# A change to a kernel

A Trainium2 kernel in raw Bass. Each change is traced through the code before it is run; then its result is given, and at the end why.

## The inputs

From the reference program:

~~~python
D_MODEL = 1024
BATCH = 1
SEQ = 1024
DEPTH = 1
CHUNK = 64
LEFT_CHUNKS = 8
BAND = (LEFT_CHUNKS + 1) * CHUNK
ATT_HEADS = 8
ATT_HEAD_DIM = 64
ATT_WIDTH = ATT_HEADS * ATT_HEAD_DIM
MAX_REL_DIST = 128
SGU_CHUNK = 128
SGU_GROUPS = 4
SGU_WIDTH = 512
SGU_GROUP_DIM = SGU_WIDTH // SGU_GROUPS
N_BRANCHES = 2
IN_WIDTH = 3 * ATT_WIDTH + 2 * SGU_WIDTH + N_BRANCHES * D_MODEL
D_FF = -(-(8 * D_MODEL) // (3 * 256)) * 256
EPS = 1e-6
_first_inputs = first_inputs
_narrow_inputs = first_inputs
D_PLE = 256
M_HEADS = 4
M_HEAD_DIM = 128
M_WIDTH = M_HEADS * M_HEAD_DIM
M_CONV = 5
M_CHUNK = 64
N_GATE = 4 * M_HEADS
A_HEADS = 8
A_KV_HEADS = 2
A_HEAD_DIM = 64
A_WIDTH = A_HEADS * A_HEAD_DIM
A_KV_WIDTH = A_KV_HEADS * A_HEAD_DIM
A_GROUP = A_HEADS // A_KV_HEADS
WINDOW = 128
A_BLOCK = 128
MIX_WIDTH = M_WIDTH + A_WIDTH
IN_WIDTH_2 = 4 * M_WIDTH + N_GATE + A_WIDTH + 2 * A_KV_WIDTH
D_FF_2 = ((-(-8 * D_MODEL // 3) + 255) // 256) * 256
ALPHA = (2 * DEPTH) ** 0.25
KW = 16
def setup_inputs(seed=0):
    out = dict(first_inputs(seed))
    for name, value in second_inputs(seed + 1).items():
        if name != "x":
            out[name + "_2"] = value
    for name, value in third_inputs(seed + 2).items():
        if name != "x":
            out[name + "_3"] = value
    return out
def setup_inputs(seed=0):
    import zlib
    import numpy as np
    out = dict(_drawn_inputs(seed))
    spreads = {}
    factors = {'conv_b_2': 35.832}
    for name, (base, spread) in spreads.items():
        noise = np.random.default_rng([zlib.crc32(name.encode()), seed]).standard_normal(out[name].shape)
        drawn = base * np.exp(spread * noise) if base else spread * noise
        out[name] = __import__('jax').numpy.asarray(drawn.astype(out[name].dtype))
    for name, factor in factors.items():
        out[name] = (out[name] * factor).astype(out[name].dtype)
    return out
~~~

## The kernel

This version passes the check below. Parts that the changes do not touch are left out, as marked.

~~~python
from contextlib import ExitStack, contextmanager
import numpy as np
import concourse.bass as bass
from concourse import mybir
F32 = mybir.dt.float32
F32R = mybir.dt.float32r
ALU = mybir.AluOpType
ACT = mybir.ActivationFunctionType
P = 128
TOK = 1024
HALF = 512
D = 1024
KT = D // P
TT = TOK // P
# ... lines 15 to 19 left out
        self.q_t, self.k_t, self.v_tok, self.v_t, self.scores = q_t, k_t, v_tok, v_t, scores
        self.probs, self.probs_t, self.total, self.bias = probs, probs_t, total, bias
class Turns:
    def __init__(self, engine):
        self.engine, self.base, self.per, self.reg, self.start = engine, {}, {}, None, {}
        self.turn = self.block = 0
    def count(self, name):
        n = self.base.get(name, 0)
        return n if self.reg is None or not self.per.get(name) else self.reg * self.per[name] + n
    def next(self, name):
        self.base[name] = self.base.get(name, 0) + 1
        return self.count(name)
    def some(self, name):
        return self.base.get(name, 0) > 0
    @contextmanager
    def loop(self, times, **per):
        first, turn, block = dict(self.base), self.turn, self.block
        with self.engine.Fori(0, times) as i:
            self.reg, self.per = i, per
            yield i
        self.reg, self.per = None, {}
        for name in {*self.base, *first}:
            grown = self.base.get(name, 0) - first.get(name, 0)
            assert grown == per.get(name, 0), (name, grown, per.get(name, 0))
            self.base[name] = first.get(name, 0) + grown * times
        assert (self.turn - turn) % 2 == 0 and (self.block - block) % 2 == 0
class Chain:
    def __init__(self, engine, sem):
        self.engine, self.sem, self.n, self.waited = engine, sem, 0, 0
    def link(self, instruction):
        instruction.then_inc(self.sem, 1)
        self.n += 1
        return instruction
    def sync(self):
        if self.n > self.waited:
            self.engine.wait_ge(self.sem, self.n)
            self.waited = self.n
# ... lines 57 to 73 left out
TAPS = 5
# ... lines 75 to 78 left out
HEADS = 8
HEAD_PAIRS = HEADS // 2
SGU_TILES = 4
CONV_TILES = 4
CONV_TAPS = 31
# ... lines 84 to 90 stand in the diff
def keys_2(p):
    first, last = max(0, p - 1), min(TT - 1, p + 1)
    return first * P, (last + 1 - first) * P, (first - p + 1) * P
BIAS_3 = [(0, 512, 0), (0, 512, 512)] + [((p - 2) * P, 576, 1024) for p in range(2, 6)] \
    + [(512, 512, 1600), (512, 512, 2112)]
N_BIAS_3 = 2624
def keys_3(p):
    return BIAS_3[p]
def mixer_program(nc, x_t, blocks, n_blocks, params, consts, bias_1, bias_2, bias_3, sgu_rows, sgu_w, p_t,
                  out_t):
    with ExitStack() as ctx:
        def at(name, kib, shape, dtype=F32):
            return nc.alloc_sbuf_tensor_at(name, shape, dtype, offset=RESERVED + int(kib * 1024))
        ctx.enter_context(nc.sbuf_tensor("arena", [P, 52 * 1024 - 256], F32))
# ... lines 105 to 112 left out
        ident = at("ident", 202.125, [P, P])
        mean_w = at("mean_w", 202.625, [P, P])
        small = at("small", 203.125, [P, 64])
        square = at("square", 180, [P, 2, TOK])
        rstd = at("rstd", 188, [P, TOK])
        normed = at("normed", 192, [P, 2, TOK])
        next_sum = at("next_sum", 24, [P, TOK])
        out_rows = at("out_rows", 24, [P, KT, TOK])
        def attention_buffers(base, kib, probs_kib, bias_kib, bias_width):
# ... lines 122 to 129 stand in the diff
        att_lo = at("att_lo", 136, [P, 4, TOK], F32R)
        u_t = at("u_t", 88, [P, SGU_TILES, TOK])
        vs_t = at("vs_t", 152, [P, 2, TOK])
# ... lines 133 to 170 left out
        wts = at("wts", 152.625, [P, 3, TT + 1, P])
        h_tok = at("h_tok", 124, [P, TT, P])
        mix_t = at("mix_t", 178.1875, [P, TOK])
# ... lines 174 to 182 stand in the diff
        ple = at("ple", 144, [P, KT, TOK])
        ple_gate = at("ple_gate", 120, [P, 2, TOK])
        glu_par = at("glu_par", 203.375, [P, 2, GLU_PAR])
        pair_par = at("pair_par", 203.6875, [P, 6])
# ... lines 187 to 190 left out
        c_lo = at("c_lo", 136.5, [P, CONV_TILES, TOK], F32R)
        c_hi = at("c_hi", 152.5, [P, CONV_TILES, TOK], F32R)
        z_conv = [at(f"z_conv{j}", kib, [P, TOK])[:, :] for j, kib in enumerate((168.5, 172.5, 192, 196))]
# ... lines 194 to 203 stand in the diff
        hi_split, w_split, w_used = sem("hi_split"), sem("w_split"), sem("w_used")
        acc_full = [sem("acc_full0"), sem("acc_full1")]
        acc_free = [sem("acc_free0"), sem("acc_free1")]
# ... lines 207 to 209 left out
        rows_ready, hi_ready, lo_ready = sem("rows_ready"), sem("hi_ready"), sem("lo_ready")
        squared, square_used = sem("squared"), sem("square_used")
        sum_ready, centred = sem("sum_ready"), sem("centred")
        exp_done, p_ready = sem("exp_done"), sem("p_ready")
        turned_full, turned_copied, pv_done = sem("turned_full"), sem("turned_copied"), sem("pv_done")
# ... lines 215 to 222 left out
        v_chain, s_chain = sem("v_chain"), sem("s_chain")
        def col(name, k=0):
            return par[:, COL[name] + k:COL[name] + k + 1]
        block = ctx.enter_context(nc.Block())
        def claim(e, t):
            s = t.turn % 2
            if t.some(f"acc{s}"):
                e.wait_ge(acc_free[s], t.count(f"acc{s}"))
            return s
        def await_acc(e, t):
            s = t.turn % 2
            e.wait_ge(acc_full[s], t.next(f"acc{s}"))
            t.turn += 1
            return s
        def pass_acc(t, turns=1):
            for _ in range(turns):
                t.next(f"acc{t.turn % 2}")
                t.turn += 1
# ... lines 241 to 243 left out
        def take_block(pe, t):
            pe.wait_ge(w_split, t.next("block"))
            t.block += 1
            return (t.block - 1) % 2
        def take_turn(pe, t):
            t.next(f"acc{t.turn % 2}")
            t.turn += 1
        def product(pe, t, pieces, fresh, parts_from=None):
# ... lines 252 to 263 left out
            ins.then_inc(acc_full[s], 1)
# ... lines 265 to 272 left out
        def turn_tiles(pe, t, source):
# ... lines 274 to 276 left out
            ins.then_inc(acc_full[s], 1)
# ... lines 278 to 284 left out
        def sum_squares(pe, t, tiles=KT, weights=None):
# ... lines 286 to 319 left out
        def inverse_root(act, ch, out, source, eps, scale=1.0):
            ch.link(act.activation(out, source, ACT.Ln, bias=col(eps), scale=scale))
            ch.sync()
            return act.activation(out, out, ACT.Exp, scale=-0.5)
# ... lines 324 to 335 left out
        def norm_scalar(act, t, ch, mode, centre=False, rows=False, eps="eps6", beta=None,
# ... lines 337 to 346 left out
            elif not summed:
# ... lines 348 to 350 left out
                first = not rows and not t.some("acc0")
# ... lines 352 to 381 left out
        def sum_tiles(dve, t, ch, centre, rows):
            for k in range(KT + 1):
                if rows and k < KT:
                    s = await_acc(dve, t)
                    dve.tensor_tensor(h[:, k, :], h[:, k, :], acc[s], ALU.add).then_inc(acc_free[s], 1)
# ... lines 387 to 389 left out
                if not centre:
                    dve.wait_ge(squared, t.next("squared"))
# ... lines 392 to 410 left out
        def sum_next_square(dve, t, j):
            dve.wait_ge(squared, t.next("squared"))
# ... lines 413 to 417 left out
            if j == KT - 1:
                dve.tensor_tensor(rstd[:, :], old, square[:, j % 2, :], ALU.add).then_inc(sum_ready, 1)
            else:
                dve.tensor_tensor(next_sum[:, :], old, square[:, j % 2, :], ALU.add).then_inc(square_used, 1)
                t.next("square_used")
        def norm_vector(dve, t, ch, mode, gain, centre=False, rows=False, summed=False):
            if not summed:
                sum_tiles(dve, t, ch, centre, rows)
            if centre:
                s = await_acc(dve, t)
# ... lines 428 to 436 left out
            for k in range(KT + 1):
                if k < KT:
                    if k >= 2 and mode == "hold":
                        dve.wait_ge(hi_ready, t.next("hi_ready"))
# ... lines 441 to 443 left out
                    dve.scalar_tensor_tensor(out=row, in0=h[:, k, :], scalar=col(gain, k), in1=rstd[:, :],
                                             op0=ALU.mult, op1=ALU.mult).then_inc(rows_ready, 1)
# ... lines 446 to 449 left out
            if mode == "hold":
                t.next("hi_ready")
                dve.wait_ge(hi_ready, t.next("hi_ready"))
        def expect_parts(t, n):
            before = t.base.get("lo_ready", 0)
            for _ in range(n):
                t.next("hi_ready")
                t.next("lo_ready")
            return before
        def await_parts(pe, t, n):
            for _ in range(n):
                t.next("hi_ready")
# ... lines 462 to 564 stand in the diff
                dve.tensor_tensor(h[:, j, :], h[:, j, :], acc[s], ALU.add).then_inc(acc_free[s], 1)
        def projections_tensor(pe, t):
            feature_block(pe, t)
            turn_tiles(pe, t, band.v_t)
            feature_block(pe, t)
            await_all_taken(pe, t)
        def qkv_scalar(act, t, a):
            for dst, scale in ((a.v_t[:, :], 1.0), (a.q_t[:, :], 0.125),
                               (a.v_tok[:, :, :].rearrange("p a b -> p (a b)"), 1.0), (a.k_t[:, :], 1.0)):
                s = await_acc(act, t)
# ... lines 575 to 581 stand in the diff
                    t.next("hi_ready")
# ... lines 583 to 597 stand in the diff
                ch.reset()
        def att1_vector(dve, t, ch):
            ch.reset()
            with t.loop(2, acc0=20, acc1=20, exp_done=32, bias_in=2, hi_ready=2, lo_ready=2) as i:
                for q in range(2):
                    pass_acc(t, 4)
                    dve.wait_ge(bias_in, t.next("bias_in") * 16)
                    att_vector(dve, t, ch, band, keys_1)
# ... lines 606 to 609 left out
        def sgu_tensor(pe, t):
# ... lines 611 to 621 left out
            for g in range(SGU_TILES):
# ... lines 623 to 626 left out
                ins.then_inc(acc_full[s], 1)
# ... lines 628 to 630 left out
        def sgu_scalar(act, t, ch):
            act.wait_ge(lo_ready, t.count("lo_ready"))
            act.dma_start(sgu_par[:, :, :], sgu_rows.rearrange("r n -> (r n)").partition_broadcast(P)).then_inc(sgu_in, 16)
            for pair in range(2):
                for q in range(2):
                    s = await_acc(act, t)
                    act.activation(vs_t[:, q, :], acc[s], ACT.Gelu_apprx_tanh).then_inc(acc_free[s], 1)
                for j in (2 * pair, 2 * pair + 1):
                    s = await_acc(act, t)
# ... lines 640 to 642 left out
            act.activation(small[:, 24:32], small[:, 32:48].rearrange("p (n two) -> p n two", two=2)[:, :, 1],
                           ACT.Sqrt, bias=col("eps6")).then_inc(std_ready, 1)
            for j in range(SGU_TILES):
                s = await_acc(act, t)
                act.activation(u_t[:, j, :], acc[s], ACT.Gelu_apprx_tanh).then_inc(acc_free[s], 1)
            for g in range(SGU_TILES):
                pass_acc(t)
                act.wait_ge(rows_ready, t.next("rows_ready"))
# ... lines 651 to 810 left out
        def conv_inputs(act, t):
            for part in range(2):
                s = await_acc(act, t)
                act.activation(conv_in[:, part, 4:TOK + 4], acc[s], ACT.Copy).then_inc(acc_free[s], 1)
        def gates_scalar(act, t, ch):
            act.dma_start(masks[:, :, :], consts[:, 2 * P:4 * P].rearrange("p (a b) -> p a b", b=P)).then_inc(mask_in, 16)
            s = await_acc(act, t)
            act.activation(gate_rows[:, :], acc[s], ACT.Identity, bias=col("gate_b")).then_inc(acc_free[s], 1)
# ... lines 819 to 821 left out
            act.activation(soft[:, :], soft[:, :], ACT.Ln, bias=1.0).then_inc(soft_ready, 1)
            t.next("soft_ready")
            conv_inputs(act, t)
            s = await_acc(act, t)
# ... lines 826 to 828 left out
            s = await_acc(act, t)
            act.activation(g_all[:, :, :].rearrange("p a b -> p (a b)"), acc[s][:, 0:HALF], ACT.Copy,
                           scale=float(D)).then_inc(acc_free[s], 1)
            ch.sync()
        def gates_vector(dve, t, ch):
# ... lines 834 to 857 left out
            dve.tensor_scalar(m_rows[:, :], m_rows[:, :], -1.0, None, ALU.mult).then_inc(rows_done, 1)
# ... lines 859 to 871 left out
            for n in range(TT):
                back = TT - 1 - n
                if n:
                    g = g_all[:, n - 1, 0:4].unsqueeze(1).to_broadcast([P, n, 4])
                    ch.link(dve.tensor_tensor(a_col[:, 0, n, 0:n, :], a_col[:, 0, n - 1, 0:n, :], g, ALU.add))
                    g = g_all[:, back + 1, 32:36].unsqueeze(1).to_broadcast([P, n, 4])
                    ch.link(dve.tensor_tensor(a_col[:, 1, back, back + 1:TT, :], a_col[:, 1, back + 1, back + 1:TT, :],
                                              g, ALU.add))
                ch.link(dve.tensor_copy(a_col[:, 0, n, n, :], c_col[:, n, 0:4]))
                ch.link(dve.tensor_copy(a_col[:, 1, back, back, :], c_col[:, back, 32:36]))
                ch.sync()
            ch.link(dve.memset(conv_in[:, :, 0:4], 0.0))
            ch.link(dve.memset(conv_in[:, :, TOK + 4:TOK + 8], 0.0))
# ... lines 885 to 891 stand in the diff
                feature_block(pe, t)
                await_parts(pe, t, 1)
                row_block(pe, t, [(mix_hi[:, :], mix_lo[:, :])])
            feature_block(pe, t)
            feature_block(pe, t)
            s = t.turn % 2
            pe.wait_ge(acc_free[s], t.count(f"acc{s}"))
            if t.some("num"):
# ... lines 900 to 907 left out
            for way in range(2):
# ... lines 909 to 912 left out
                ins.then_inc(acc_full[s], 1)
# ... lines 914 to 917 left out
            def score(i):
                s = claim(pe, t)
                for j in range(TT):
                    ins = pe.matmul(acc[s][:, j * P:(j + 1) * P], conv_out[:, 1, j * P:(j + 1) * P],
                                    conv_out[:, 0, i * P:(i + 1) * P], start=True, stop=True)
                ins.then_inc(acc_full[s], 1)
                t.next(f"acc{s}")
                t.turn += 1
# ... lines 926 to 948 left out
        def head_scalar(act, t, ch, rows):
# ... lines 950 to 952 left out
            def conv_silu(part):
                act.wait_ge(conv_summed, t.next("conv_summed"))
                act.activation(conv_out[:, part, :], conv_out[:, part, :], ACT.Silu,
                               bias=head_par[:, TAPS + part * (TAPS + 1):TAPS + 1 + part * (TAPS + 1)])\
# ... lines 957 to 960 left out
            s = await_acc(act, t)
            act.activation(vm_t[:, :], acc[s], ACT.Copy).then_inc(acc_free[s], 1)
            conv_silu(1)
            s = await_acc(act, t)
            act.activation(o_gate[:, :], acc[s], ACT.Sigmoid).then_inc(acc_free[s], 1)
            act.wait_ge(num_full, t.next("num"))
            act.activation(v_one[:, :, 0:P], NUM[0].rearrange("p (a b) -> p a b", b=P), ACT.Copy).then_inc(num_free, 1)
# ... lines 968 to 970 left out
            for i in range(TT):
# ... lines 972 to 975 left out
                for way, tiles in enumerate((range(i), range(i + 1, TT))):
                    for j in tiles:
                        ins = act.activation(wts[:, i % 3, j + way, :], r_all[:, way, i * P:(i + 1) * P], ACT.Exp,
                                             bias=a_head[:, way, i, j:j + 1])
# ... lines 980 to 982 left out
            act.activation(stats[:, 32:40], stats[:, 16:32].rearrange("p (n two) -> p n two", two=2)[:, :, 1], ACT.Sqrt,
                           bias=col("eps6")).then_inc(soft_ready, 1)
# ... lines 985 to 990 left out
        def head_vector(dve, t, ch, head, rows):
# ... lines 992 to 1046 left out
            def take_sums(i):
# ... lines 1048 to 1058 left out
                dve.scalar_tensor_tensor(out=h_tok[:, i, :], in0=num[:, HALF:HALF + P], scalar=stats[:, 3:4],
                                         in1=h_tok[:, i, :], op0=ALU.mult, op1=ALU.add).then_inc(num_free, 1)
# ... lines 1061 to 1081 left out
            dve.tensor_tensor(h_tok[:, :, :], h_tok[:, :, :], stats[:, 32:40].unsqueeze(2).to_broadcast([P, TT, P]),
                              ALU.mult).then_inc(h_ready, 1)
            dve.wait_ge(num_full, t.next("num"))
            dve.scalar_tensor_tensor(out=mix_t[:, :], in0=NUM[0], scalar=head_par[:, HEAD_PAR - 1:HEAD_PAR],
                                     in1=o_gate[:, :], op0=ALU.mult, op1=ALU.mult).then_inc(num_free, 1)
# ... lines 1087 to 1104 left out
        def window_tensor(pe, t):
# ... lines 1106 to 1109 left out
            turn_tiles(pe, t, local.v_t)
            feature_block(pe, t)
            for n in range(HEAD_PAIRS):
                if n:
                    await_parts(pe, t, 1)
                    row_block(pe, t, [(att2_hi[:, :], att2_lo[:, :])])
                await_all_taken(pe, t)
                att_tensor(pe, t, local, keys_2, next_block=n < HEAD_PAIRS - 1)
# ... lines 1118 to 1126 stand in the diff
            pass_acc(t, KT)
            act.wait_ge(lo_ready, t.count("lo_ready"))
            for dst in (local.v_t[:, :], local.k_t[:, :], local.v_tok[:, :, :].rearrange("p a b -> p (a b)")):
                s = await_acc(act, t)
                act.activation(dst, acc[s], ACT.Copy).then_inc(acc_free[s], 1)
            for n in range(HEAD_PAIRS):
                act.dma_start(local.bias[:, :, 0:3 * P], bias_2[n]).then_inc(bias_in, 16)
                s = await_acc(act, t)
                act.activation(local.q_t[:, :], acc[s], ACT.Copy, scale=0.125).then_inc(acc_free[s], 1)
# ... lines 1136 to 1142 left out
            ch.link(dve.tensor_scalar(small[:, 40:48], par[:, COL["sink"]:COL["sink"] + 8], -1.0, None, ALU.mult))
# ... lines 1144 to 1157 left out
        def ple_scalar(act, t, ch):
# ... lines 1159 to 1164 left out
            for n in range(KT):
                s = await_acc(act, t)
                act.activation(ple[:, n, :], acc[s], ACT.Copy).then_inc(acc_free[s], 1)
            act.wait_ge(lo_ready, t.count("lo_ready"))
            def gates(first):
                for q in range(2):
                    if not first:
                        act.wait_ge(ple_used, t.next("ple_used"))
                    s = await_acc(act, t)
# ... lines 1174 to 1177 left out
        def ple_vector(dve, t, ch):
# ... lines 1179 to 1184 left out
            with t.loop(KT // 2, acc0=1, acc1=1) as i:
                for q in range(2):
# ... lines 1187 to 1194 left out
                    dve.tensor_tensor(row, row, ple_gate[:, q, :], ALU.add).then_inc(ple_used, 1)
# ... lines 1196 to 1267 left out
        def group_sums(pe, t, squares_of):
            pe.wait_ge(group_in, 16)
            pe.wait_ge(squared, t.next("squared"))
            s = claim(pe, t)
            for half in range(2):
                c = slice(half * HALF, (half + 1) * HALF)
                ins = pe.matmul(acc[s][:, c], group_w[:, :], squares_of[:, c], start=True, stop=True)
            ins.then_inc(acc_full[s], 1)
            take_turn(pe, t)
        def conv_scalar(act, t, ch):
            act.dma_start(group_w[:, :], consts[:, 4 * P:5 * P]).then_inc(group_in, 16)
            pass_acc(t)
            for k in range(CONV_TILES):
                if k < CONV_TILES - 1:
                    act.wait_ge(centred, t.next("centred"))
                else:
                    act.wait_ge(acc_free[(t.turn - 1) % 2], t.count(f"acc{(t.turn - 1) % 2}"))
                squares(act, t, k, conv_sum[:, k, :])
            t.next("square_used")
            s = await_acc(act, t)
            inverse_root(act, ch, rstd[:, :], acc[s], "eps6", 2.0).then_inc(acc_free[s], 1)
            for k in range(CONV_TILES):
                row = conv_sum[:, k, :]
                act.wait_ge(rows_ready, t.next("rows_ready"))
# ... lines 1292 to 1295 left out
            def square_group(g):
                act.activation(square3[:, g % 3, :], y_conv[:, g, :], ACT.Square).then_inc(squared, 1)
            for g in range(CONV_TILES):
                s = await_acc(act, t)
                act.activation(y_conv[:, g, :], acc[s], ACT.Identity, bias=col("pw_b", g)).then_inc(acc_free[s], 1)
# ... lines 1301 to 1305 left out
            for g in range(CONV_TILES):
                s = await_acc(act, t)
                inverse_root(act, ch, square3[:, g % 3, :], acc[s], "eps6").then_inc(acc_free[s], 1)
                act.wait_ge(rows_ready, t.next("rows_ready"))
# ... lines 1310 to 1315 left out
        def gate_group(dve, ch, t, y, root, gain, z):
            ch.link(dve.scalar_tensor_tensor(out=y, in0=y, scalar=gain, in1=root, op0=ALU.mult, op1=ALU.mult))
            ch.sync()
            dve.tensor_tensor(y, y, z, ALU.mult).then_inc(rows_ready, 1)
        def conv_vector(dve, t, ch):
# ... lines 1321 to 1324 left out
            s = await_acc(dve, t)
# ... lines 1326 to 1332 left out
            for k in range(CONV_TILES + 1):
                if k < CONV_TILES:
                    row = conv_sum[:, k, :]
                    dve.scalar_tensor_tensor(out=row, in0=row, scalar=col("cln_g", k), in1=rstd[:, :],
                                             op0=ALU.mult, op1=ALU.mult).then_inc(rows_ready, 1)
# ... lines 1338 to 1340 left out
            for g in range(CONV_TILES):
                s = t.turn % 2
                pass_acc(t)
                dve.wait_ge(acc_free[s], t.count(f"acc{s}"))
                gate_group(dve, ch, t, y_conv[:, g, :], square3[:, g % 3, :], col("gn_conv", g), z_conv[g])
                split_lo(dve, t, y_conv[:, g, :], c_hi[:, g, :], c_lo[:, g, :])
            add_rows(dve, t, ch)
# ... lines 1348 to 1354 stand in the diff
        def near_rows(pe, t):
            await_parts(pe, t, 1)
            row_block(pe, t, [(att2_hi[:, :], att2_lo[:, :])])
        def near_tensor(pe, t):
            feature_block(pe, t)
# ... lines 1360 to 1373 stand in the diff
                s = await_acc(act, t)
# ... lines 1375 to 1381 stand in the diff
                t.next("lo_ready")
            def project(pair, first):
                own = COL["pairs"] + pair * PAIR_PAR
                act.dma_start(local.bias[:, :, :], bias_3[bass.ds(pair, 1)].rearrange("a p s k -> p (a s) k"))\
                    .then_inc(bias_in, 16)
                ch.link(act.activation(pair_par[:, 0:4], par[:, bass.ds(own, 4)], ACT.Copy))
                ch.sync()
                ch.link(act.activation(pair_par[:, 5:6], pair_par[:, 0:1], ACT.Copy, scale=0.125))
                ch.sync()
                take(local.v_t[:, :], ACT.Copy)
                take(local.q_t[:, :], ACT.Identity, 0.125, pair_par[:, 5:6])
                if not first:
                    take_root()
                take(local.v_tok[:, :, :].rearrange("p a b -> p (a b)"), ACT.Copy)
                take(local.k_t[:, :], ACT.Identity, 1.0, pair_par[:, 1:2])
                if not first:
                    split_gated()
                ch.link(act.activation(pair_par[:, 4:5], par[:, bass.ds(own + 4, 1)], ACT.Copy))
# ... lines 1400 to 1418 stand in the diff
            take_root()
            split_gated()
            pass_acc(t, KT)
        def near_vector(dve, t, ch):
            def gated_outputs():
                t.next("squared")
# ... lines 1425 to 1431 stand in the diff
            att_vector(dve, t, ch, local, keys_3)
            ch.reset()
            with t.loop(HEAD_PAIRS - 1, acc0=15, acc1=15, exp_done=16, bias_in=1, squared=1, hi_ready=1, lo_ready=1):
# ... lines 1435 to 1445 left out
        def _(sp):
# ... lines 1447 to 1454 left out
        def _(pool):
# ... lines 1456 to 1461 left out
            def split_block(slot):
                whole = raw[:, slot, :]
                hi = w_hi[:, slot, :, :].rearrange("p a b -> p (a b)")
                pool.tensor_tensor(hi, whole, nothing, ALU.add).then_inc(hi_split, 1)
# ... lines 1466 to 1479 left out
        def _(pe):
# ... lines 1481 to 1502 left out
        def _(act):
            t, ch = Turns(act), Chain(act, s_chain)
            act.dma_start(par[:, :], params).then_inc(const_in, 16)
            act.dma_start(ident[:, :], consts[:, 0:P]).then_inc(const_in, 16)
# ... lines 1507 to 1533 left out
        def _(dve):
# ... lines 1535 to 1563 left out
def ffn_blocks(w_in, w_out):
    hidden = w_in.shape[1] // 2 // P
    for i in range(hidden // 2 + 1):
        columns = [c for k in (2 * i, 2 * i + 1) if k < hidden for c in (k, hidden + k)]
        rows = row_blocks(w_out, 2 * i - 2, 2) if i else []
# ... lines 1569 to 1636 left out
def near_bias(rpb):
    table = np.full((HEADS, P, N_BIAS_3), NEG, np.float32)
    for p in (0, 1, 2, 6, 7):
        first, count, at = BIAS_3[p]
# ... lines 1641 to 1725 left out
~~~

## The check

Each version is built for the chip and then run in the instruction-level simulator with its race detector on. The run must end, and the outputs must be finite and agree with the reference within bounds. A version can fail by a data race, a semaphore race, a deadlock, NaN or inf, wrong values, a read of memory that it has not written, or a refusal by the build. The simulator fills memory that was never written with NaN and refuses most reads of bytes that still belong to an earlier tile.

## Change 1, to the kernel above

~~~diff
--- before.py
+++ after.py
@@ -84,7 +84,6 @@
 REACH = CONV_TAPS // 2
 GLU_PAR = CONV_TAPS + 3
 PAIR_PAR = 5
-UNITS = [(side, p) for side in range(2) for p in range(TT)]
 def keys_1(p):
     first = max(0, p - 4)
     return first * P, (p + 1 - first) * P, ATT_BIAS_1 - (p + 1 - first) * P
@@ -122,8 +121,9 @@
             return Buffers(
                 q_t=at(base + "q_t", kib, [P, TOK]), k_t=at(base + "k_t", kib + 4, [P, TOK]),
                 v_tok=at(base + "v_tok", kib + 8, [P, TT, P]), v_t=at(base + "v_t", kib + 12, [P, TOK]),
-                scores=at(base + "scores", kib + 12, [P, 2, 640]), probs_t=at(base + "probs_t", kib + 17, [P, 2, 5, P]),
-                total=at(base + "att_sum", kib + 22, [P, TOK]), probs=at(base + "probs", probs_kib, [P, 3, 640]),
+                scores=at(base + "scores", kib + 12, [P, 2, 640]),
+                probs_t=at(base + "probs_t", kib + 17, [P, 2, 2, 5, P]),
+                total=at(base + "att_sum", kib + 27, [P, TOK]), probs=at(base + "probs", probs_kib, [P, 2, 2, 640]),
                 bias=at(base + "bias", bias_kib, [P, 2, bias_width]))
         band = attention_buffers("band_", 88, 152, 190, ATT_BIAS_1)
         att_hi = at("att_hi", 120, [P, 4, TOK], F32R)
@@ -174,9 +174,9 @@
         mix_hi = at("mix_hi", 174.1875, [P, TOK], F32R)
         mix_lo = at("mix_lo", 120, [P, TOK], F32R)
         stats = at("stats", 194, [P, 64])
-        local = attention_buffers("local_", 120, 146, 161.5, N_BIAS_3)
-        att2_hi = at("att2_hi", 153.5, [P, TOK], F32R)
-        att2_lo = at("att2_lo", 157.5, [P, TOK], F32R)
+        local = attention_buffers("local_", 120, 151, 169, N_BIAS_3)
+        att2_hi = at("att2_hi", 161, [P, TOK], F32R)
+        att2_lo = at("att2_lo", 165, [P, TOK], F32R)
         p_rows = at("p_rows", 120, [P, 2, TOK])
         p_hi = at("p_hi", 176, [P, 2, TOK], F32R)
         p_lo = at("p_lo", 184, [P, 2, TOK], F32R)
@@ -194,10 +194,11 @@
         y_conv = at("y_conv", 120, [P, CONV_TILES, TOK])
         square3 = at("square3", 180, [P, 3, TOK])
         z_att = at("z_att", 192, [P, TOK])
+        near_square = at("near_square", 196, [P, TOK])
         acc_all = ctx.enter_context(nc.psum_tensor("acc", [P, 4 * TOK], F32))
         acc = [acc_all[:, s * TOK:(s + 1) * TOK] for s in range(2)]
-        turned = acc_all[:, 2 * TOK:3 * TOK]
-        att_out = acc_all[:, 3 * TOK:4 * TOK]
+        turned = [acc_all[:, 2 * TOK + b * HALF:2 * TOK + (b + 1) * HALF] for b in range(3)]
+        att_out = acc_all[:, 2 * TOK + 3 * HALF:4 * TOK]
         def sem(name):
             return ctx.enter_context(nc.semaphore(name))
         raw_in = [sem("raw_in0"), sem("raw_in1")]
@@ -462,103 +463,134 @@
                 t.next("lo_ready")
             pe.wait_ge(lo_ready, t.count("lo_ready"))
         def att_tensor(pe, t, a, keys, next_block=True):
-            def score(n):
-                side, p = UNITS[n]
-                rows = slice(64 * side, 64 * side + 64)
+            def rows_of(side):
+                return slice(64 * side, 64 * side + 64)
+            def score(p):
                 first, count, _ = keys(p)
-                s = claim(pe, t)
+                slots = []
+                for _ in range(2):
+                    slots.append(claim(pe, t))
+                    take_turn(pe, t)
                 for c0 in range(0, count, 512):
                     c1 = min(count, c0 + 512)
-                    ins = pe.matmul(acc[s][:, c0:c1], a.q_t[rows, p * P:(p + 1) * P],
-                                    a.k_t[rows, first + c0:first + c1], start=True, stop=True)
-                ins.then_inc(acc_full[s], 1)
-                t.next(f"acc{s}")
-                t.turn += 1
-            def turn_probs(n):
-                side, p = UNITS[n]
+                    for side in range(2):
+                        ins = pe.matmul(acc[slots[side]][:, c0:c1], a.q_t[rows_of(side), p * P:(p + 1) * P],
+                                        a.k_t[rows_of(side), first + c0:first + c1], start=True, stop=True)
+                        if c1 == count:
+                            ins.then_inc(acc_full[slots[side]], 1)
+            def turn_probs(p):
                 count = keys(p)[1]
-                pe.wait_ge(p_ready, t.next("p_ready"))
-                for c in range(-(-count // P)):
+                def turn(bank, side, c, at):
                     w = min(P, count - c * P)
-                    ins = pe.transpose(turned[0:w, c * P:(c + 1) * P], a.probs[:, n % 3, c * P:c * P + w], ident[:, :])
-                ins.then_inc(turned_full, 1)
-            def weigh_values(n):
-                side, p = UNITS[n]
+                    return pe.transpose(turned[bank][0:w, at * P:(at + 1) * P],
+                                        a.probs[:, p % 2, side, c * P:c * P + w], ident[:, :])
+                for side in range(2):
+                    pe.wait_ge(p_ready, t.next("p_ready"))
+                    if p:
+                        pe.wait_ge(turned_copied, t.next("turned_copied"))
+                    for c in range(min(4, -(-count // P))):
+                        ins = turn(side, side, c, c)
+                    ins.then_inc(turned_full, 1)
+                if p and keys(p - 1)[1] > HALF:
+                    pe.wait_ge(turned_copied, t.next("turned_copied"))
+                if count > HALF:
+                    for side in range(2):
+                        ins = turn(2, side, 4, side)
+                    ins.then_inc(turned_full, 1)
+            def weigh_values(p):
                 first, count, _ = keys(p)
-                cols = slice(64 * side, 64 * side + 64)
                 tiles = -(-count // P)
+                if p == TT - 1:
+                    for _ in range(3 if count > HALF else 2):
+                        pe.wait_ge(turned_copied, t.next("turned_copied"))
                 for c in range(tiles):
                     w = min(P, count - c * P)
-                    ins = pe.matmul(att_out[cols, p * P:(p + 1) * P], a.v_tok[0:w, first // P + c, cols],
-                                    a.probs_t[0:w, n % 2, c, :], start=(c == 0), stop=(c == tiles - 1))
-                ins.then_inc(pv_done, 1)
-            for n in range(len(UNITS) + 3):
-                if n < len(UNITS):
+                    for side in range(2):
+                        ins = pe.matmul(att_out[rows_of(side), p % 4 * P:(p % 4 + 1) * P],
+                                        a.v_tok[0:w, first // P + c, rows_of(side)],
+                                        a.probs_t[0:w, p % 2, side, c, :], start=(c == 0), stop=(c == tiles - 1))
+                if p % 4 == 3:
+                    ins.then_inc(pv_done, 1)
+            for n in range(TT + 2):
+                if n < TT:
                     score(n)
-                if n == len(UNITS) and next_block:
+                if n == TT and next_block:
                     feature_block(pe, t)
-                if n >= 3:
-                    pe.wait_ge(turned_copied, t.next("turned_copied"))
-                if 2 <= n <= len(UNITS) + 1:
-                    turn_probs(n - 2)
-                if n >= 3:
-                    weigh_values(n - 3)
+                if 1 <= n <= TT:
+                    turn_probs(n - 1)
+                if n >= 2:
+                    weigh_values(n - 2)
         def att_vector(dve, t, ch, a, keys, sink=None):
-            for n in range(len(UNITS) + 1):
-                if n < len(UNITS):
-                    side, p = UNITS[n]
-                    _, count, bias_at = keys(p)
-                    s = await_acc(dve, t)
-                    seed = small[:, 60 + n % 2:61 + n % 2] if sink is None else sink(side)
-                    if sink is None:
-                        ch.link(dve.memset(seed, 3e38))
+            def take_scores(p):
+                _, count, bias_at = keys(p)
+                slots = [await_acc(dve, t) for _ in range(2)]
+                if sink is None:
+                    ch.link(dve.memset(small[:, 60:61], 3e38))
+                    ch.sync()
+                for side, s in enumerate(slots):
+                    dve.tensor_tensor_reduce(
+                        out=a.scores[:, side, 0:count], in0=acc[s][:, 0:count],
+                        in1=a.bias[:, side, bias_at:bias_at + count], scale=-1.0,
+                        scalar=small[:, 60:61] if sink is None else sink(side), op0=ALU.add, op1=ALU.min,
+                        accum_out=small[:, side:side + 1]).then_inc(acc_free[s], 1)
+            def norm_probs(p):
+                count = keys(p)[1]
+                for side in range(2):
+                    dve.wait_ge(exp_done, t.next("exp_done"))
+                    total = small[:, 2 + side:3 + side]
+                    if sink is not None:
+                        ch.link(dve.tensor_tensor(total, total, small[:, 6 + side:7 + side], ALU.add))
                         ch.sync()
-                    dve.tensor_tensor_reduce(
-                        out=a.scores[:, n % 2, 0:count], in0=acc[s][:, 0:count],
-                        in1=a.bias[:, side, bias_at:bias_at + count], scale=-1.0,
-                        scalar=seed, op0=ALU.add, op1=ALU.min,
-                        accum_out=small[:, n % 2:n % 2 + 1]).then_inc(acc_free[s], 1)
-                if n >= 1:
-                    b = (n - 1) % 2
-                    count = keys(UNITS[n - 1][1])[1]
-                    dve.wait_ge(exp_done, t.next("exp_done"))
-                    total = small[:, 2 + b:3 + b]
-                    if sink is not None:
-                        ch.link(dve.tensor_tensor(total, total, small[:, 6 + b:7 + b], ALU.add))
-                        ch.sync()
-                    ch.link(dve.reciprocal(small[:, 4 + b:5 + b], total))
+                    ch.link(dve.reciprocal(small[:, 4 + side:5 + side], total))
                     ch.sync()
-                    probs = a.probs[:, (n - 1) % 3, 0:count]
-                    dve.tensor_scalar(probs, probs, small[:, 4 + b:5 + b], None,
-                                      ALU.mult).then_inc(p_ready, 1)
-        def att_scalar(act, t, ch, a, keys, sink=None):
-            for n in range(len(UNITS) + 2):
-                if n < len(UNITS):
-                    side, p = UNITS[n]
-                    count = keys(p)[1]
-                    s = t.turn % 2
-                    pass_acc(t)
-                    act.wait_ge(acc_free[s], t.count(f"acc{s}"))
-                    if sink is not None:
-                        ch.link(act.activation(small[:, 6 + n % 2:7 + n % 2], small[:, n % 2:n % 2 + 1], ACT.Exp,
-                                               bias=sink(side)))
-                    act.activation(a.probs[:, n % 3, 0:count], a.scores[:, n % 2, 0:count], ACT.Exp, scale=-1.0,
-                                   bias=small[:, n % 2:n % 2 + 1],
-                                   accum_out=small[:, 2 + n % 2:3 + n % 2]).then_inc(exp_done, 1)
-                if n >= 2:
-                    count = keys(UNITS[n - 2][1])[1]
+                    probs = a.probs[:, p % 2, side, 0:count]
+                    dve.tensor_scalar(probs, probs, small[:, 4 + side:5 + side], None, ALU.mult).then_inc(p_ready, 1)
+            for p in range(TT + 1):
+                if p >= 1:
+                    norm_probs(p - 1)
+                if p < TT:
+                    take_scores(p)
+        def att_scalar(act, t, ch, a, keys, sink=None, bias=None):
+            def exponential(p, side):
+                count = keys(p)[1]
+                s = t.turn % 2
+                pass_acc(t)
+                act.wait_ge(acc_free[s], t.count(f"acc{s}"))
+                if sink is not None:
+                    ch.link(act.activation(small[:, 6 + side:7 + side], small[:, side:side + 1], ACT.Exp,
+                                           bias=sink(side)))
+                act.activation(a.probs[:, p % 2, side, 0:count], a.scores[:, side, 0:count], ACT.Exp,
+                               scale=-1.0, bias=small[:, side:side + 1],
+                               accum_out=small[:, 2 + side:3 + side]).then_inc(exp_done, 1)
+            def copy_turned(p):
+                count = keys(p)[1]
+                for side in range(2):
+                    full = min(4, count // P)
                     act.wait_ge(turned_full, t.next("turned_full"))
-                    if n >= 4:
-                        act.wait_ge(pv_done, t.next("pv_done"))
-                    t_full, w = count // P, count % P
-                    ins = act.activation(a.probs_t[:, n % 2, 0:t_full, :],
-                                         turned[:, 0:t_full * P].rearrange("p (c q) -> p c q", q=P), ACT.Copy)
-                    if w:
-                        ins = act.activation(a.probs_t[0:w, n % 2, t_full, :],
-                                             turned[0:w, t_full * P:(t_full + 1) * P], ACT.Copy)
-                    ins.then_inc(turned_copied, 1)
-            t.next("pv_done")
-            act.wait_ge(pv_done, t.next("pv_done"))
+                    act.activation(a.probs_t[:, p % 2, side, 0:full, :],
+                                   turned[side][:, 0:full * P].rearrange("p (c q) -> p c q", q=P), ACT.Copy)\
+                        .then_inc(turned_copied, 1)
+                if count > HALF:
+                    w = count - HALF
+                    act.wait_ge(turned_full, t.next("turned_full"))
+                    act.activation(a.probs_t[0:w, p % 2, :, 4, :],
+                                   turned[2][0:w, 0:2 * P].rearrange("p (s q) -> p s q", q=P), ACT.Copy)\
+                        .then_inc(turned_copied, 1)
+            def take_outputs(half):
+                act.wait_ge(pv_done, t.next("pv_done"))
+                if half == 0 and t.some("lo_ready"):
+                    act.wait_ge(lo_ready, t.count("lo_ready"))
+                func, offset = (ACT.Copy, 0.0) if bias is None else (ACT.Identity, bias)
+                ch.link(act.activation(a.total[:, half * HALF:(half + 1) * HALF], att_out, func, bias=offset))
+            for n in range(TT + 2):
+                if n < TT:
+                    for side in range(2):
+                        exponential(n, side)
+                if n in (5, 9):
+                    take_outputs(n // 9)
+                if 1 <= n <= TT:
+                    copy_turned(n - 1)
+            ch.sync()
         def add_rows(dve, t, ch):
             for j in range(KT):
                 s = await_acc(dve, t)
@@ -575,7 +607,7 @@
                 act.activation(dst, acc[s], ACT.Copy, scale=scale).then_inc(acc_free[s], 1)
         def att1_tensor(pe, t):
             feature_block(pe, t, parts_from=expect_parts(t, KT))
-            with t.loop(2, acc0=20, acc1=20, block=6, p_ready=32, turned_copied=32, hi_ready=2, lo_ready=2):
+            with t.loop(2, acc0=20, acc1=20, block=6, p_ready=32, turned_copied=40, hi_ready=2, lo_ready=2):
                 for _ in range(2):
                     projections_tensor(pe, t)
                     att_tensor(pe, t, band, keys_1)
@@ -583,15 +615,12 @@
                     t.next("lo_ready")
         def att1_scalar(act, t, ch):
             ch.reset()
-            with t.loop(2, acc0=20, acc1=20, turned_full=32, pv_done=32, hi_ready=2, lo_ready=2) as i:
+            with t.loop(2, acc0=20, acc1=20, turned_full=40, pv_done=4, hi_ready=2, lo_ready=2) as i:
                 for q in range(2):
                     act.dma_start(band.bias[:, :, :], bias_1[bass.ds(2 * i + q, 1)].rearrange("a p s k -> p (a s) k"))\
                         .then_inc(bias_in, 16)
                     qkv_scalar(act, t, band)
                     att_scalar(act, t, ch, band, keys_1)
-                    act.wait_ge(lo_ready, t.count("lo_ready"))
-                    ch.link(act.activation(band.total[:, :], att_out, ACT.Copy))
-                    ch.sync()
                     split_hi(act, t, band.total[:, :],
                              att_hi[:, bass.ds(2 * i + q, 1), :].rearrange("p a n -> p (a n)"))
                     t.next("lo_ready")
@@ -885,7 +914,7 @@
             ch.link(dve.memset(v_one[:, :, P:P + 1], 1.0))
             dve.wait_ge(mask_in, 16)
             ch.reset()
-        NUM = [turned, att_out]
+        NUM = [acc_all[:, 2 * TOK:3 * TOK], acc_all[:, 3 * TOK:4 * TOK]]
         def head_tensor(pe, t, rows):
             if rows:
                 feature_block(pe, t)
@@ -1118,9 +1147,6 @@
             await_parts(pe, t, 1)
             row_block(pe, t, [(att2_hi[:, :], att2_lo[:, :])])
         def take_total(act, t, ch, a, hi):
-            act.wait_ge(lo_ready, t.count("lo_ready"))
-            ch.link(act.activation(a.total[:, :], att_out, ACT.Copy))
-            ch.sync()
             split_hi(act, t, a.total[:, :], hi)
             t.next("lo_ready")
         def window_scalar(act, t, ch):
@@ -1348,7 +1374,7 @@
         def near_projections(pe, t, first):
             feature_block(pe, t)
             if not first:
-                group_sums(pe, t, square[:, 1, :])
+                group_sums(pe, t, near_square[:, :])
             turn_tiles(pe, t, local.v_t)
             feature_block(pe, t)
             feature_block(pe, t)
@@ -1360,14 +1386,14 @@
             near_projections(pe, t, True)
             await_all_taken(pe, t)
             att_tensor(pe, t, local, keys_3)
-            with t.loop(HEAD_PAIRS - 1, acc0=15, acc1=15, block=6, p_ready=16, turned_copied=16, squared=1,
+            with t.loop(HEAD_PAIRS - 1, acc0=15, acc1=15, block=6, p_ready=16, turned_copied=20, squared=1,
                         hi_ready=1, lo_ready=1):
                 near_projections(pe, t, False)
                 near_rows(pe, t)
                 await_all_taken(pe, t)
                 att_tensor(pe, t, local, keys_3)
                 skip_block(pe, t)
-            group_sums(pe, t, square[:, 1, :])
+            group_sums(pe, t, near_square[:, :])
             near_rows(pe, t)
         def near_scalar(act, t, ch):
             def take(dst, func, scale=1.0, bias=0.0):
@@ -1375,7 +1401,7 @@
                 act.activation(dst, acc[s], func, scale=scale, bias=bias).then_inc(acc_free[s], 1)
             def take_root():
                 s = await_acc(act, t)
-                inverse_root(act, ch, rstd[:, :], acc[s], "eps6").then_inc(acc_free[s], 1)
+                inverse_root(act, ch, near_square[:, :], acc[s], "eps6").then_inc(acc_free[s], 1)
             def split_gated():
                 act.wait_ge(rows_ready, t.next("rows_ready"))
                 split_hi(act, t, local.total[:, :], att2_hi[:, :])
@@ -1400,19 +1426,16 @@
                 ch.sync()
                 take(z_att[:, :], ACT.Silu, 1.0, pair_par[:, 3:4])
             def outputs():
-                ch.link(act.activation(local.total[:, :], att_out, ACT.Identity, bias=pair_par[:, 2:3]))
-                ch.sync()
-                act.activation(square[:, 1, :], local.total[:, :], ACT.Square).then_inc(squared, 1)
+                act.activation(near_square[:, :], local.total[:, :], ACT.Square).then_inc(squared, 1)
             project(0, True)
-            att_scalar(act, t, ch, local, keys_3)
+            att_scalar(act, t, ch, local, keys_3, bias=pair_par[:, 2:3])
             outputs()
             ch.reset()
-            with t.loop(HEAD_PAIRS - 1, acc0=15, acc1=15, turned_full=16, pv_done=16, rows_ready=1, hi_ready=1,
+            with t.loop(HEAD_PAIRS - 1, acc0=15, acc1=15, turned_full=20, pv_done=2, rows_ready=1, hi_ready=1,
                         lo_ready=1) as i:
                 project(i + 1, False)
                 pass_acc(t, KT)
-                att_scalar(act, t, ch, local, keys_3)
-                act.wait_ge(lo_ready, t.count("lo_ready"))
+                att_scalar(act, t, ch, local, keys_3, bias=pair_par[:, 2:3])
                 outputs()
                 ch.reset()
             take(local.v_t[:, :], ACT.Copy)
@@ -1425,7 +1448,7 @@
                 s = t.turn % 2
                 pass_acc(t)
                 dve.wait_ge(acc_free[s], t.count(f"acc{s}"))
-                gate_group(dve, ch, t, local.total[:, :], rstd[:, :], pair_par[:, 4:5], z_att[:, :])
+                gate_group(dve, ch, t, local.total[:, :], near_square[:, :], pair_par[:, 4:5], z_att[:, :])
                 split_lo(dve, t, local.total[:, :], att2_hi[:, :], att2_lo[:, :])
             pass_acc(t, 5)
             dve.wait_ge(bias_in, t.next("bias_in") * 16)
~~~

### Trace

1. Hunks in order.
   - `UNITS` goes.
   - `probs_t` becomes [P,2,2,5,P] (10 KiB), `probs` [P,2,2,640] (10 KiB), and `total` moves to base+27.
   - `local` moves: probs 151, bias 169, att2_hi 161, att2_lo 165.
   - `near_square` is new at 196.
   - `turned` becomes three banks and `att_out` one bank.
   - The three attention functions handle both sides per query tile.
   - Loop constants change for `turned_copied`, `turned_full` and `pv_done`.
   - `NUM` is spelled out from `acc_all`.
   - The total copy moves into `att_scalar`, taking a bias in the near phase.
   - `near_square` replaces `square[:, 1, :]` and `rstd` there.

2. SBUF layout.
   - Band base 88: scores 100-105, probs_t 105-115, total 115-119, under att_hi at 120. Probs run 152-162.
   - Local base 120: scores 132-137, probs_t 137-147, total 147-151, probs 151-161, att2_hi 161-165, att2_lo 165-169. Bias is 2·2624·4 = 20992 bytes, so 169-189.5.
   - No two of these meet. Bias now covers square (180-188) and the start of rstd (188-192). That explains `near_square` at 196-200, beside z_att at 192-196.
   - Band probs grow over 159.5-162; the placements of several buffers are left out, so that strip stays undetermined.

3. Does the near bias DMA trample conv data? square3 (180-192) is read by DVE in `gate_group`. ACT waits `rows_ready` per group in `for g in range(CONV_TILES)`, and the increment is on the multiply after the root was used. Thus the last root read precedes `project(0)`. c_hi ends at 168.5, below 169; the old bias at 161.5 overlapped it. For group_w, the new bias span above the old 182 lies inside square3, and near_square lies on z_conv[3]; group_w coexists with both in conv.

4. PSUM. `acc` holds banks 0-3; `turned[0..2]` start at columns 2048, 2560, 3072, banks 4, 5, 6; `att_out` is 3584-4095, bank 7. `NUM` keeps its old columns. Each matmul or transpose stays in one bank.

5. Counts.
   - keys_1 counts are 128, 256, 384, 512, then 640 four times. ACT copies make 16 + 4 = 20. PE waits: p=1..7 give 14, a third wait after p=4, 5, 6 gives 3, and the last `weigh_values` 3, total 20. Two per body give 40.
   - keys_3: 576 at p=2..5. PE waits 14 + 4 + 2 = 20.
   - keys_2 stays at or below 384: 16, outside a counted loop.
   - `turned_full` matches; `pv_done` rises at p=3 and 7, taken at n=5 and 9: 2 per call, 4 per band body.
   - Accumulator turns stay 16 per call, `p_ready` and `exp_done` 16.

6. Scores. With t.turn odd, slots are [1,0]; DVE builds the same list by `await_acc`, and ACT passes them in the same order. Count 640: chunk 0 writes banks 0 and 2, chunk 1 banks 1 and 3, and `c1 == count` fires once per side. The two sides are different row tiles; within a call each side keeps its own accumulator, so the two never write one bank, and the row-tile bank rule in the Trainium skill's PSUM page is respected.

7. Can DVE overwrite scores early? `norm_probs(p - 1)` waits both `exp_done` before `take_scores(p)`. The single seed `small[:, 60:61]` is rewritten at p; its readers at p-1 released `acc_free`, ACT then raised `exp_done`, and DVE waited on that before the memset. The memset is followed by `ch.sync()`. ACT's totals at 2+side for p come after `acc_free` of p, behind the norms of p-1 in DVE's queue.

8. Probs slot p%2. ACT at n=2 writes slot 0 again. At n=1 it ran `copy_turned(0)`, waiting `turned_full` for both sides. At p=6 in the band, `copy_turned(4)` at n=5 also took the third `turned_full`. PE reads are therefore over.

9. The old `pv_done` wait before probs_t reuse is gone. Copy p=2 writes slot 0, read by `weigh_values(0)`. PE does that at n=2, and `turn_probs(2)` at n=3 raises the awaited `turned_full`. Matmuls complete in program order, per the Trainium skill's TensorE page, so the later increment covers the reads. Across calls, the second `pv_done` is awaited.

10. Turned banks. For p=5, side 0 waits the first copy of p=4, side 1 the second, and the third wait precedes `turn(2, side, 4, side)`. ACT increments in that order. The p=0 transposes follow a call that collected every copy at p=7. Value reads: n=2 weighs p=0 after `turn_probs(1)` took both copies; n=9 takes its own. For count 576, w=64 writes and reads partitions 0:64 only; no unwritten row is used.

11. Bank 7. p=3 raises `pv_done`; ACT reads at n=5, before `copy_turned(4)`. PE's write for p=4 is at n=6, after `turn_probs(5)` waited copies of p=4. ACT is strict FIFO, so the read finished first. For the next call, p=0's copies come after `take_outputs(1)`. Accumulation: the sides occupy quadrants 0-1 and 2-3, so one side's start does not clear the other's bits; columns of earlier p are finished groups whose data survive.

12. Could n=5 deadlock? `weigh_values(3)` needs PE past `turn_probs(4)`, which needs `p_ready` of p=4 (ACT n=4 exponentials) and copies of p=3 (ACT n=4). `score(5)` needs frees of p=4. All precede ACT's wait. At n=8 the extra `feature_block` needs one accumulator slot, freed by `take_scores(7)`. At n=9 PE needs only copies made at ACT n=8.

13. `total` is overwritten mid-call. `take_outputs(0)` waits `lo_ready` for the count that includes the previous split. DVE issues that split before the current attention in the printed near helper and needs nothing later. `t.some("lo_ready")` is true in the band loop if the norm counted its parts; those lines are left out, though the removed unconditional wait needed the same count to guard `total`. The final `ch.sync()` covers both halves before the split or square.

14. near_square: ACT squares, PE sums, ACT waits acc_full before Ln overwrites it, DVE gates after `acc_free`, and ACT waits `rows_ready` before the next square. `pair_par[:, 2:3]` is written and synced in `project`, before its use as bias. Both calls pass it.

15. Window: bias uses 169-170.5 and 179.25-180.75. mix_hi and mix_t lie near, but PE's row block precedes the v_t result ACT awaits, and mix_t was split before `lo_ready`. Moved total, probs and att2 take places of h_tok and wts, whose heads have ended.

16. Weighing: no printed line shows a fault. The riskiest access is the half-0 read of bank 7, followed by PE's p=4 writes; `pe.wait_ge(turned_copied, t.next("turned_copied"))` in `turn_probs(5)` closes it. The remaining doubt is band probs at 159.5-162 among unprinted buffers. The forecast is a pass.

Verdict before the run: it passes the check (chance of passing: 80 in 100).

### Result

The version passed the check.

## Why change 1 passed

A near version failed with a data race:

~~~text
PsumBankConflict: PSUM bank conflict (core 0): PE WRITE(acc) and the earlier Activation READ(acc) both use PSUM bank 7, partitions 0-31, and nothing orders them: the earlier instruction is Activation instruction #46 and engine PE is only synchronized with Activation instructions through #45.
Prior Instruction I-7695 : ACT Activation wait:S[lo_ready]>=R[Activation_tmp_7692] out=[dt.float32@band_att_sum_71_set:[[1024, 128], [1, 128]]] in=[dt.float32@acc_set+3584:[[4096, 128], [1, 128]], 0, 1, 0] func=ActivationFunctionType.Copy  update:S[s_chain]++1
[cut]
~~~

From that version to this one (the hunks that bear on the fault; 10 others are left out):

~~~diff
--- before.py
+++ after.py
@@ -198,6 +198,6 @@
         acc_all = ctx.enter_context(nc.psum_tensor("acc", [P, 4 * TOK], F32))
         acc = [acc_all[:, s * TOK:(s + 1) * TOK] for s in range(2)]
-        turned = [acc_all[:, 2 * TOK + side * 5 * P:2 * TOK + (side + 1) * 5 * P] for side in range(2)]
-        att_out = [acc_all[:, 4 * TOK - (4 - i) * P:4 * TOK - (3 - i) * P] for i in range(4)]
+        turned = [acc_all[:, 2 * TOK + b * HALF:2 * TOK + (b + 1) * HALF] for b in range(3)]
+        att_out = acc_all[:, 2 * TOK + 3 * HALF:4 * TOK]
         def sem(name):
             return ctx.enter_context(nc.semaphore(name))
@@ -494,12 +502,14 @@
                 tiles = -(-count // P)
                 if p == TT - 1:
-                    for _ in range(2):
+                    for _ in range(3 if count > HALF else 2):
                         pe.wait_ge(turned_copied, t.next("turned_copied"))
                 for c in range(tiles):
                     w = min(P, count - c * P)
                     for side in range(2):
-                        ins = pe.matmul(att_out[p % 4][rows_of(side), :], a.v_tok[0:w, first // P + c, rows_of(side)],
+                        ins = pe.matmul(att_out[rows_of(side), p % 4 * P:(p % 4 + 1) * P],
+                                        a.v_tok[0:w, first // P + c, rows_of(side)],
                                         a.probs_t[0:w, p % 2, side, c, :], start=(c == 0), stop=(c == tiles - 1))
-                ins.then_inc(pv_done, 1)
+                if p % 4 == 3:
+                    ins.then_inc(pv_done, 1)
             for n in range(TT + 2):
                 if n < TT:
@@ -550,31 +560,35 @@
                     ch.link(act.activation(small[:, 6 + side:7 + side], small[:, side:side + 1], ACT.Exp,
                                            bias=sink(side)))
-                act.activation(a.probs[:, (2 * p + side) % 3, 0:count], a.scores[:, side, 0:count], ACT.Exp,
+                act.activation(a.probs[:, p % 2, side, 0:count], a.scores[:, side, 0:count], ACT.Exp,
                                scale=-1.0, bias=small[:, side:side + 1],
                                accum_out=small[:, 2 + side:3 + side]).then_inc(exp_done, 1)
-            def copy_turned(p, side):
+            def copy_turned(p):
                 count = keys(p)[1]
-                t_full, w = count // P, count % P
-                act.wait_ge(turned_full, t.next("turned_full"))
-                ins = act.activation(a.probs_t[:, p % 2, side, 0:t_full, :],
-                                     turned[side][:, 0:t_full * P].rearrange("p (c q) -> p c q", q=P), ACT.Copy)
-                if w:
-                    ins = act.activation(a.probs_t[0:w, p % 2, side, t_full, :],
-                                         turned[side][0:w, t_full * P:(t_full + 1) * P], ACT.Copy)
-                ins.then_inc(turned_copied, 1)
-            def take_outputs(p):
+                for side in range(2):
+                    full = min(4, count // P)
+                    act.wait_ge(turned_full, t.next("turned_full"))
+                    act.activation(a.probs_t[:, p % 2, side, 0:full, :],
+                                   turned[side][:, 0:full * P].rearrange("p (c q) -> p c q", q=P), ACT.Copy)\
+                        .then_inc(turned_copied, 1)
+                if count > HALF:
+                    w = count - HALF
+                    act.wait_ge(turned_full, t.next("turned_full"))
+                    act.activation(a.probs_t[0:w, p % 2, :, 4, :],
+                                   turned[2][0:w, 0:2 * P].rearrange("p (s q) -> p s q", q=P), ACT.Copy)\
+                        .then_inc(turned_copied, 1)
+            def take_outputs(half):
                 act.wait_ge(pv_done, t.next("pv_done"))
-                if p == 0 and t.some("lo_ready"):
+                if half == 0 and t.some("lo_ready"):
                     act.wait_ge(lo_ready, t.count("lo_ready"))
                 func, offset = (ACT.Copy, 0.0) if bias is None else (ACT.Identity, bias)
-                ch.link(act.activation(a.total[:, p * P:(p + 1) * P], att_out[p % 4], func, bias=offset))
+                ch.link(act.activation(a.total[:, half * HALF:(half + 1) * HALF], att_out, func, bias=offset))
             for n in range(TT + 2):
-                for side in range(2):
-                    if n < TT:
+                if n < TT:
+                    for side in range(2):
                         exponential(n, side)
-                    if 1 <= n <= TT:
-                        copy_turned(n - 1, side)
-                if n >= 2:
-                    take_outputs(n - 2)
+                if n in (5, 9):
+                    take_outputs(n // 9)
+                if 1 <= n <= TT:
+                    copy_turned(n - 1)
             ch.sync()
         def add_rows(dve, t, ch):
~~~

All PV output of an attention call goes to bank 7: `att_out = acc_all[:, 2 * TOK + 3 * HALF:4 * TOK]`, columns 3584 to 4095. PE writes four query tiles there, then ACT must read them before PE starts the fifth. The easiest place to break is that read. Here `if n in (5, 9):` puts `take_outputs(0)` ahead of `copy_turned(4)` on ACT's queue. PE's first later write, `weigh_values(4)`, runs at its n=6 after `turn_probs(5)` has waited for the copies of p=4. ScalarE is strict FIFO (skill page), so those waits also cover the read. `if p % 4 == 3:` raises `pv_done` only after the four tiles, so ACT does not read while PE writes.

The near version cut the same bank into four column pieces, `att_out[p % 4]`, and read one piece after each tile. At ACT n=2 both `copy_turned(1, side)` came first and `take_outputs(0)` last. PE's `weigh_values(1)` waited only for those copies. The message fits: the read at `acc_set+3584` waiting on `lo_ready` is instruction #46, and PE is synchronized through #45; likely the writer is `weigh_values(1)`. The message's rule is bank and partitions, not bytes; the PSUM page states the same per bank and quadrant, so disjoint columns did not help.

The trace in hindsight. The forecast was right. Step 11 decided it: it ordered the half-0 read before the copies of p=4 and those before PE's p=4 write. Its case for the next call also holds.

Step 15 is false twice. "mix_hi and mix_t lie near": side 1 of the window bias, 179.25-180.75, lies inside mix_t, 178.1875-182.1875. "take places of h_tok and wts": h_tok is 124-128 and none of the moved buffers touches it; only wts, 152.625-166.125, is overlapped.

The counts in step 5 recompute to 20 and 20. Steps 3, 12, 13 and 15 lean on left-out lines: group_w's address, `feature_block`, the near vector loop and window code. The pass settles, for the simulator, the open doubt over band probs at 159.5-162; a chip was not run.

To carry over. When PSUM outputs are read in pieces while the producer goes on, check by bank and quadrant, not by columns, that the producer's next write waits on something the reader's engine finishes after its read.
